# A change to a kernel

A Trainium2 kernel in Tile. Each change is traced through the code before it is run; then its result is given, and at the end why.

## The inputs

From the reference program:

~~~python
D_MODEL = 1024
BATCH = 1
SEQ = 256
DEPTH = 1
GRID_W = 64
CTX_LEN = 256
N_MIXERS = 4
N_MOD = 6
EPS = 1e-6
FFN_HIDDEN = -(-8 * D_MODEL // (3 * 256)) * 256
GLA_HEADS = 4
GLA_QK = D_MODEL // 2
GLA_VD = D_MODEL
GLA_DK = GLA_QK // GLA_HEADS
GLA_DV = GLA_VD // GLA_HEADS
GLA_RANK = 16
GLA_GATE_NORM = 16.0
GLA_CHUNK = 64
GLA_IN = 2 * GLA_QK + GLA_VD + D_MODEL + 2 * GLA_RANK
HY_SHORT = 3
HY_BANDS = 16
HY_EMB = 1 + 2 * HY_BANDS
HY_FILTER_DIM = 64
HY_DECAY_TARGET = 1e-2
HY_FAST_DECAY = 0.3
HY_SLOW_DECAY = 1.5
ML_HEADS = 4
ML_INNER = 2 * D_MODEL
ML_DH = ML_INNER // ML_HEADS
ML_BLOCK = 4
ML_NBLOCKS = ML_INNER // ML_BLOCK
ML_CONV = 3
ML_CHUNK = 64
S5_GROUP = 16
S5_GROUPS = D_MODEL // S5_GROUP
S5_STATE = 64
S5_DT_MIN = 1e-3
S5_DT_MAX = 1e-1
N_GLA = (DEPTH + 3) // N_MIXERS
N_HY = (DEPTH + 2) // N_MIXERS
N_ML = (DEPTH + 1) // N_MIXERS
N_S5 = DEPTH // N_MIXERS
CHUNK = 64
A_HEADS = 8
A_DK = 128
A_DV = 128
A_CONV = 4
A_W = A_HEADS * A_DV
B_HEADS = 16
def setup_inputs(seed=0):
    out = dict(first_inputs(seed))
    for name, value in second_inputs(seed + 1).items():
        if name != "x":
            out[name + "_2"] = value
    return out
def setup_inputs(seed=0):
    import zlib
    import numpy as np
    out = dict(_drawn_inputs(seed))
    spreads = {}
    factors = {'gla_norm_g': 5.529,
     'b_ada_2': 3.086,
     'b_gate_2': 8.0,
     'a_log_2': 5.908,
     'norm_a_2': 8.0,
     'rel_bias_2': 5.005,
     'ln1_b_2': 2.781,
     'b_conv_ffn_2': 7.932,
     'ln2_b_2': 2.849}
    for name, (base, spread) in spreads.items():
        noise = np.random.default_rng([zlib.crc32(name.encode()), seed]).standard_normal(out[name].shape)
        drawn = base * np.exp(spread * noise) if base else spread * noise
        out[name] = jnp.asarray(drawn.astype(out[name].dtype))
    for name, factor in factors.items():
        out[name] = (out[name] * factor).astype(out[name].dtype)
    return out
~~~

## The kernel

This version passes the check below. Parts that the changes do not touch are left out, as marked.

~~~python
from contextlib import ExitStack
import concourse.bass as bass
import concourse.tile as tile
from concourse import mybir
from concourse._compat import with_exitstack
F32 = mybir.dt.float32
F32R = mybir.dt.float32r
I32 = mybir.dt.int32
ACT = mybir.ActivationFunctionType
ALU = mybir.AluOpType
AX = mybir.AxisListType
PSUM = bass.MemoryType.PSUM
T = 256
D = 1024
KT = D // 128
# ... lines 16 to 25 left out
        n += w
    return out, n
COLS, NCOLS = _table(("c", 16), ("modb", 48), ("ng0", 8), ("ng2", 8), ("glag", 2), ("c2", 8), ("adab", 48),
                     ("conva", 96), ("convf", 132), ("bconvf", 44), ("norma", 1), ("alog", 8), ("dtb", 8),
# ... lines 30 to 35 stand in the diff
        self.hi = [net.t([128, 2, T], "c2", dt=F32R) for _ in range(nk // 2)]
        self.lo = [net.t([128, 2, T], "c2", dt=F32R) for _ in range(nk // 2)]
    def h(self, k, s=slice(None)):
        return self.hi[k // 2][:, k % 2, s]
    def l(self, k, s=slice(None)):
        return self.lo[k // 2][:, k % 2, s]
def tok(t):
    return slice(t * 128, t * 128 + 128)
class Net:
    def __init__(self, ctx, tc, a, dump=None):
        self.tc, self.nc, self.a, self.dump = tc, tc.nc, a, dump or {}
        self.te, self.ve, self.sc, self.gp = tc.nc.tensor, tc.nc.vector, tc.nc.scalar, tc.nc.gpsimd
        self.sb = ctx.enter_context(tc.tile_pool(name="sb", bufs=1))
        self.ps = ctx.enter_context(tc.tile_pool(name="ps", bufs=1, space=PSUM))
        self.dram = ctx.enter_context(tc.tile_pool(name="dram", bufs=1, space=bass.MemoryType.DRAM))
        self.n = 0
        self.n_split = 0
        self.share = 0
# ... lines 54 to 59 stand in the diff
    def bank(self, shape=None, tag="aux", bufs=4):
        self.n += 1
        b = self.ps.tile([128, 512], F32, name=f"{tag}_{self.n}", tag=tag, bufs=bufs)
        if shape is None:
# ... lines 64 to 73 left out
    def out(self, name, ap):
        if name in self.dump:
            self.nc.sync.dma_start(out=self.dump[name], in_=ap)
    def consts(self):
# ... lines 78 to 90 left out
        self.after = self.t([128, 128], "after")
        sel(self.after, ones, -1, 1, -1, 128)
        self.before = self.t([128, 128], "before")
# ... lines 94 to 114 left out
        for s in (1, -1):
# ... lines 116 to 119 left out
            self.mask.append(m)
# ... lines 121 to 123 left out
    def row(self, name, c):
        o, w = ROWS[name]
        r = self.t([128, 512], "c2")
        self.gp.dma_start(out=r, in_=self.a["rows"][0:1, o + c * 512:o + c * 512 + 512].partition_broadcast(128))
        return r
    def power(self, m, n):
        r = self.t([128, n], f"rsr{n}", bufs=4)
        self.gp.tensor_tensor(out=r, in0=m, in1=self.mhalf[:, 0:n], op=ALU.pow)
        return r
    def rsqrt(self, ss, scale, eps, n):
        m = self.t([128, n], f"rsm{n}", bufs=4)
        self.ve.tensor_scalar(out=m, in0=ss, scalar1=scale, scalar2=eps, op0=ALU.mult, op1=ALU.add)
        return self.power(m, n)
    def sumsq(self, x, n, out):
        j = self.t([128, 512], "junk", bufs=2)
        self.sc.activation(out=j[:, 0:n], in_=x, func=ACT.Square, accum_out=out)
    def rms(self, halves):
        s2 = self.t([128, 2], "s2", bufs=4)
        for c in range(2):
            self.sumsq(halves[c], 512, s2[:, c:c + 1])
        ss = self.t([128, 1], "ss", bufs=4)
        self.ve.tensor_tensor(out=ss, in0=s2[:, 0:1], in1=s2[:, 1:2], op=ALU.add)
        return self.rsqrt(ss, 1.0 / D, EPS, 1)
    def sigmoid_small(self, x, n, tag):
        r = self.t([128, n], tag)
        self.sc.activation(out=r, in_=x, func=ACT.Exp, scale=-1.0)
        self.ve.tensor_scalar(out=r, in0=r, scalar1=1.0, scalar2=None, op0=ALU.add)
        self.ve.reciprocal(out=r, in_=r)
# ... lines 152 to 154 left out
        self.ve.tensor_tensor(out=r, in0=r, in1=x, op=ALU.mult)
# ... lines 156 to 160 left out
    def raw_tile(self, nk, n):
        return self.t([128, nk, n], "raw")
    def raw(self, w, k0, nk, *cols):
        r = self.raw_tile(nk, sum(n for _, n in cols))
        o = 0
        for c0, n in cols:
            self.nc.sync.dma_start(
                out=r[:, :, o:o + n], in_=w[k0 * 128:(k0 + nk) * 128, c0:c0 + n].rearrange("(k p) n -> p k n", p=128))
            o += n
        return r
    def split(self, r):
        h = self.t(list(r.shape), "wh", dt=F32R)
        self.sc.copy(out=h, in_=r)
        l = self.t(list(r.shape), "wl", dt=F32R)
        self.n_split += 1
        eng = self.gp if self.share and self.n_split % self.share == 0 else self.ve
        eng.tensor_tensor(out=l, in0=r, in1=h.bitcast(F32), op=ALU.subtract)
        return h, l
    def plan(self):
        a = self.a
        out = []
        def cols(w, *first, n=512):
            for c in first:
                step = 4 if n == 512 else 8
                out.append([(w, k, step, (c, n)) for k in range(0, KT, step)])
        def rows(w, nk):
            first = nk % 4
            for k0, n in ([(0, first)] if first else []) + [(k, 4) for k in range(first, nk, 4)]:
                out.append([(w, k0, n, (c, 512)) for c in (0, 512)])
        def pairs(w):
            for c in range(0, FF, 256):
                out.append([(w, k, 4, (c, 256), (FF + c, 256)) for k in (0, 4)])
# ... lines 193 to 195 left out
        rows(a["gla_w_out"], KT)
        pairs(a["ffn_w_in"])
        rows(a["ffn_w_out"], KF)
# ... lines 199 to 206 left out
        cols(w, *(b + 3 * D + 512 * c for c in (2, 3, 0, 1)))
        rows(a["w_branch_b"], KT)
        rows(a["w_branch_a"], KT)
        rows(a["w_o"], KT)
# ... lines 211 to 216 stand in the diff
        blocks = []
        for w, k0, nk, *c in self.chunks[len(self.loaded)]:
            r = self.raw(w, k0, nk, *c)
            if r.shape[2] < 512:
                blocks.append((k0, c[0][0], *self.split(r)))
# ... lines 222 to 232 stand in the diff
            while q:
                try:
                    next(q[0])
                    break
                except StopIteration:
                    q.pop(0)
    def drain(self, q):
        while q:
            self.tick()
    def mm3(self, out, sh, sl, mh, ml, first, last):
        te = self.te
        te.matmul(out=out, lhsT=sh, rhs=mh, start=first, stop=False)
        te.matmul(out=out, lhsT=sh, rhs=ml, start=False, stop=False)
        te.matmul(out=out, lhsT=sl, rhs=mh, start=False, stop=last)
    def token_block(self, p, block, x, tt, nk=KT):
        k0, _, h, l = block
        s = tok(tt)
        for i in range(h.shape[1]):
            k = k0 + i
            self.mm3(p, x.h(k, s), x.l(k, s), h[:, i, :], l[:, i, :], k == 0, k == nk - 1)
    def by_token(self, blocks, x, n=512, apart=False):
        ps = [self.bank([128, n], "mm") for _ in range(2)]
        for t, b in ([(t, b) for t in range(2) for b in blocks] if apart else
                     [(t, b) for b in blocks for t in range(2)]):
            self.token_block(ps[t], b, x, t)
            if t or apart:
                self.tick()
        return ps
    def by_channel(self, p, blocks, x, c, m=128):
        for k0, _, h, l in blocks:
            for i in range(h.shape[1]):
                k = k0 + i
                self.mm3(p, h[:, i, c:c + m], l[:, i, c:c + m], x.h(k), x.l(k), k == 0, k == KT - 1)
    def channel_banks(self, blocks, x):
        te = self.te
        ps = [self.bank([128, 2, T], "mm") for _ in range(2)]
        for k0, _, h, l in blocks:
            for i in range(h.shape[1]):
                k = k0 + i
                for n in range(4):
                    c = slice(n * 128, n * 128 + 128)
                    p, j = ps[n // 2], n % 2
                    te.matmul(out=p[:, j, :], lhsT=h[:, i, c], rhs=x.h(k), start=k == 0 and j == 0, stop=False)
                    te.matmul(out=p[:, j, :], lhsT=h[:, i, c], rhs=x.l(k), start=False, stop=False)
                    te.matmul(out=p[:, j, :], lhsT=l[:, i, c], rhs=x.h(k), start=False,
                              stop=k == KT - 1 and j == 1)
            self.tick()
        return ps
    def channel_banks_by_token(self, blocks, x):
        out = [self.bank([128, 2, T]) for _ in range(2)]
        for t, p in enumerate(self.by_token(blocks, x, apart=True)):
            u = self.t([128, 512], "c2")
            self.sc.copy(out=u, in_=p)
            for i in range(4):
# ... lines 287 to 296 stand in the diff
                    [(b, t) for t in range(2) for b in blocks]
            for b, t in order:
                self.token_block(p[t][b[1] // 512], b, x, t, nk)
                if k == nk or t:
                    self.tick()
        for tt in range(2):
            finish(tt, p[tt])
    def modulated(self, xn, A, B, x, tt):
        s = tok(tt)
        for b in range(2):
            p = self.bank([128, 4, 128])
            tmp = self.t([128, 4, 128], "hT", bufs=3)
            for i in range(4):
                self.te.transpose(out=p[:, i, :], in_=xn[b][:, i * 128:(i + 1) * 128], identity=self.ident)
            for i in range(4):
# ... lines 312 to 314 left out
                self.ve.tensor_scalar(out=tmp[:, i, :], in0=p[:, i, :], scalar1=A[:, k:k + 1],
                                      scalar2=B[:, k:k + 1], op0=ALU.mult, op1=ALU.add)
# ... lines 317 to 320 left out
    def transposed(self, y, x, b, tt, scale):
        s = tok(tt)
# ... lines 323 to 331 left out
    def mods_first(self):
        nc, te, ve = self.nc, self.te, self.ve
        w = self.a["mod_w"]
        cs = self.cs = self.silu_small(self.col("c"), 16, "silc")
        ch = self.t([128, 16], "csh", dt=F32R)
        ve.tensor_copy(out=ch, in_=cs)
        cl = self.t([128, 16], "csl", dt=F32R)
        ve.tensor_tensor(out=cl, in0=cs, in1=ch.bitcast(F32), op=ALU.subtract)
        rows = [self.bank([2, 512], "mm") for _ in range(4)]
        for k in range(KT):
            r = self.raw_tile(4, 512)
# ... lines 343 to 351 stand in the diff
            (self.sc.copy if j % 2 else ve.tensor_copy)(out=r, in_=rows[j])
            for c in range(4):
                te.transpose(out=p[:, 4 * j + c, :], in_=r[:, c * 128:(c + 1) * 128], identity=self.ident[0:2, 0:2])
        b = self.col("modb")[:, 0:16]
        g = self.col("ng0")
        self.AB0 = []
        for z in range(2):
            A = self.t([128, 8], f"A0{z}")
            B = self.t([128, 8], f"B0{z}")
            ve.tensor_tensor(out=B, in0=p[:, 0:8, z], in1=b[:, 0:8], op=ALU.add)
            ve.tensor_tensor(out=A, in0=p[:, 8:16, z], in1=b[:, 8:16], op=ALU.add)
            ve.scalar_tensor_tensor(out=A, in0=A, scalar=1.0, in1=g, op0=ALU.add, op1=ALU.mult)
            self.AB0.append((A, B))
    def mod_unit(self, w, c0, cs, step):
        acc = self.t([128, 512], "c2")
        for k0 in (0, 4):
            r = self.raw(w, k0, 4, (c0, 512))
            for i in range(4):
                k = k0 + i
                c = cs[:, k * step:k * step + 1]
                if k == 0:
                    self.ve.tensor_scalar(out=acc, in0=r[:, i, :], scalar1=c, scalar2=None, op0=ALU.mult)
                else:
                    self.ve.scalar_tensor_tensor(out=acc, in0=r[:, i, :], scalar=c, in1=acc,
                                                 op0=ALU.mult, op1=ALU.add)
        return acc
    def mod_col(self, w, j, cs, step, bias, tag):
        m = self.t([128, 8], tag)
        for u in range(2):
            acc = self.mod_unit(w, j * D + u * 512, cs, step)
# ... lines 382 to 385 left out
            self.ve.tensor_tensor(out=m[:, c], in0=p, in1=bias[:, 8 * j + 4 * u:8 * j + 4 * u + 4], op=ALU.add)
            yield
        self.m[tag] = m
    def mod_row(self, w, j, cs, step, bias, tag, gain=None):
        g = []
        for u in range(2):
            acc = self.mod_unit(w, j * D + u * 512, cs, step)
# ... lines 393 to 395 left out
            self.ve.tensor_tensor(out=r, in0=p, in1=r, op=ALU.add)
            if gain:
                self.gp.tensor_tensor(out=r, in0=r, in1=self.row(gain, u), op=ALU.mult)
            g.append(r)
            yield
        self.m[tag] = g
    def bg(self, n=1):
        for _ in range(n):
            while self.side:
                try:
                    next(self.side[0])
                    break
                except StopIteration:
                    self.side.pop(0)
    def need(self, *tags):
        for tag in tags:
            while tag not in self.m:
                self.bg()
    def start_side(self):
        w, b = self.a["mod_w"], self.col("modb")
        c2 = self.silu_small(self.col("c2"), 8, "silc2")
        w2, b2 = self.a["w_ada"], self.col("adab")
        self.side = [
            self.mod_row(w, 2, self.cs, 2, "modb2", "g1", "ng1"),
            self.mod_col(w, 3, self.cs, 2, b, "sh1"), self.mod_col(w, 4, self.cs, 2, b, "sc1"),
            self.mod_row(w, 5, self.cs, 2, "modb5", "g2", "ng3"),
# ... lines 422 to 426 left out
    def scale_col(self, tag, gain=None):
        self.need(tag)
        A = self.t([128, 8], "A" + tag)
        if gain is None:
            self.ve.tensor_scalar(out=A, in0=self.m[tag], scalar1=1.0, scalar2=None, op0=ALU.add)
# ... lines 432 to 442 stand in the diff
            ve.tensor_scalar(out=xn, in0=xin[c], scalar1=r, scalar2=None, op0=ALU.mult)
            p = self.bank([128, 4, 128])
            for i in range(4):
# ... lines 446 to 452 stand in the diff
            for j in range(2):
                k = 2 * i + j
                self.sc.activation(out=x.h(k), in_=u[:, j, :], func=ACT.Identity,
                                   scale=A[:, k:k + 1], bias=B[:, k:k + 1])
                self.ve.tensor_scalar(out=u[:, j, :], in0=u[:, j, :], scalar1=A[:, k:k + 1],
                                      scalar2=B[:, k:k + 1], op0=ALU.mult, op1=ALU.add)
            self.ve.tensor_tensor(out=x.lo[i], in0=u, in1=x.hi[i].bitcast(F32), op=ALU.subtract)
        return x
    def log_decays(self, p, g, z):
        te, ve, sc, gp = self.te, self.ve, self.sc, self.gp
        a = self.t([33, T], "glr", bufs=2)
        gp.memset(a[32:33, :], 1.0)
        sc.copy(out=a[0:32, :], in_=p)
        for t in range(2):
            for d in range(2):
                yield
                p = self.bank()
                te.matmul(out=p, lhsT=a[:, tok(t)], rhs=self.wg[d])
# ... lines 471 to 476 left out
    def context_keys(self, g, kc, kend):
        te, ve, sc = self.te, self.ve, self.sc
        for t in range(2):
            for d in range(2):
                yield
# ... lines 482 to 490 left out
                kend[d, t] = x
    def gla_scores(self, g, q, k, qm, diag, off):
        te, ve, sc, gp = self.te, self.ve, self.sc, self.gp
        km, E = {}, {}
        for t in range(2):
            both = []
            for d in range(2):
                qm[d, t] = self.t([128, 4, 128], "c2")
                km[d, t] = self.t([128, 4, 128], "c2")
                E[d, t] = self.t([128, 3, 4], "ecol", bufs=4)
                last = 127 if d == 0 else 0
                for i in range(2):
                    yield
# ... lines 504 to 508 left out
                    eq = self.t([128, 2, 130], "eq", bufs=2)
                    ek = self.t([128, 2, 128], "ek", bufs=2)
                    sc.activation(out=eq, in_=p, func=ACT.Exp, scale=1.0 / 16)
                    sc.activation(out=ek, in_=p[:, :, 0:128], func=ACT.Exp, scale=-1.0 / 16)
                    ve.tensor_tensor(out=qm[d, t][:, hs, :], in0=eq[:, :, 0:128], in1=q[i][:, :, tok(t)], op=ALU.mult)
                    ve.tensor_tensor(out=km[d, t][:, hs, :], in0=ek, in1=k[i][:, :, tok(t)], op=ALU.mult)
# ... lines 515 to 518 left out
                yield
                p = self.bank([128, 4, 128])
                for h in range(4):
                    te.matmul(out=p[:, h, :], lhsT=km[d, t][:, h, :], rhs=qm[d, t][:, h, :])
# ... lines 523 to 525 left out
                both.append(x)
            gp.tensor_tensor(out=both[0], in0=both[0], in1=both[1], op=ALU.add)
            diag.append(both[0])
        for d in range(2):
            t0, t1 = (0, 1) if d == 0 else (1, 0)
            yield
            def scale(v, t, n):
                ve.tensor_tensor(out=v, in0=v, in1=self.wide(E[d, t][:, n, :], 128), op=ALU.mult)
            scale(km[d, t0], t0, 1)
            scale(qm[d, t0], t0, 0)
            scale(qm[d, t1], t1, 0)
            yield
# ... lines 538 to 558 stand in the diff
            p = self.bank([128, 2, 256])
            for i in range(2):
# ... lines 561 to 567 stand in the diff
            r2 = self.rsqrt(ss, 1.0 / 256, EPS, 2)
            for i in range(2):
                u = y[t, c][:, i * 256:(i + 1) * 256]
                ve.scalar_tensor_tensor(out=u, in0=p[:, i, :], scalar=r2[:, i:i + 1], in1=u,
                                        op0=ALU.mult, op1=ALU.mult)
            yield
            p = self.bank([128, 4, 128])
            s = tok(t)
            for i in range(4):
                te.transpose(out=p[:, i, :], in_=y[t, c][:, i * 128:(i + 1) * 128], identity=self.ident)
            for i in range(4):
                k = 4 * c + i
                gc = gcol[:, i % 2:i % 2 + 1]
# ... lines 581 to 595 stand in the diff
        for d in range(2):
            gp.dma_start(out=self.wg[d], in_=self.a["gla_gate"][:, d * 512:(d + 1) * 512])
# ... lines 598 to 604 stand in the diff
            side.append(self.log_decays(p, g, z))
        b = self.take()
        qk = []
        for n, s in enumerate((1.0, 128.0 ** -0.5)):
            if n:
                b = self.take()
            u = []
            for p in self.channel_banks(b, xl):
                u.append(self.t([128, 2, T], "c2"))
# ... lines 614 to 620 stand in the diff
                    sc.copy(out=kc[-1], in_=p)
        side.append(self.context_keys(g, kc, kend))
        side.append(self.gla_scores(g, qk[1], qk[0], qm, diag, off))
        for c in range(2):
            for t, p in enumerate(self.by_token(self.take(), xl)):
# ... lines 626 to 644 stand in the diff
        for c in range(2):
            y = self.t([128, 512], "c2")
            self.ve.scalar_tensor_tensor(out=y, in0=p[c], scalar=r, in1=g[c], op0=ALU.mult, op1=ALU.mult)
            self.ve.tensor_tensor(out=self.x[tt][c], in0=self.x[tt][c], in1=y, op=ALU.add)
    def ffn_up(self, x, act):
        out = X(self, KF)
        for c in range(KF // 2):
            b = self.take()
            ps = self.channel_banks(b, x) if c else self.channel_banks_by_token(b, x)
# ... lines 654 to 657 left out
    def first(self):
        ve = self.ve
        y = self.gla()
        A = self.scale_col("sc1", self.col("ng2"))
        self.need("g1", "sh1")
        x = X(self, KT)
        def finish(tt, p):
            self.add_normed(tt, p, self.m["g1"])
            for c in range(2):
                self.out(f"lat1{tt}{c}", self.x[tt][c])
            r = self.rms(self.x[tt])
            xn = [self.t([128, 512], "c2") for _ in range(2)]
# ... lines 670 to 676 stand in the diff
            ve.tensor_tensor(out=s, in0=s, in1=u, op=ALU.mult)
            return s
        s = self.ffn_up(x, act)
        self.need("g2", "sh2")
        A2 = self.scale_col("sc2")
        x2 = X(self, KT)
        def finish2(tt, p):
            self.add_normed(tt, p, self.m["g2"])
            for c in range(2):
                self.out(f"lat2{tt}{c}", self.x[tt][c])
            self.modulated(self.x[tt], A2, self.m["sh2"], x2, tt)
        self.project(s, KF, finish2)
        return x2
    def delta_gates(self, ps):
        ve, sc, te = self.ve, self.sc, self.te
        ea = self.t([128, 8], "ea")
        sc.activation(out=ea, in_=self.col("alog"), func=ACT.Exp)
        G = []
        for t in range(2):
            ba = self.t([128, 16], "ba", bufs=2)
            ve.tensor_copy(out=ba, in_=ps[t])
            beta = self.sigmoid_small(ba[:, 0:8], 8, f"beta{t}")
            a = self.t([128, 8], f"a{t}")
            ve.tensor_tensor(out=a, in0=ba[:, 8:16], in1=self.col("dtb"), op=ALU.add)
            u = self.t([128, 8], "sp_u", bufs=2)
            sc.activation(out=u, in_=a, func=ACT.Abs)
            sc.activation(out=u, in_=u, func=ACT.Exp, scale=-1.0)
            z = self.t([128, 8], "sp_z", bufs=2)
            ve.tensor_scalar(out=z, in0=u, scalar1=2.0, scalar2=None, op0=ALU.add)
            ve.reciprocal(out=z, in_=z)
            ve.tensor_tensor(out=z, in0=z, in1=u, op=ALU.mult)
            w = self.t([128, 8], "sp_w", bufs=2)
            ve.tensor_tensor(out=w, in0=z, in1=z, op=ALU.mult)
            p = self.t([128, 8], "sp_p", bufs=2)
            ve.tensor_scalar(out=p, in0=w, scalar1=1.0 / 15, scalar2=1.0 / 13, op0=ALU.mult, op1=ALU.add)
            for n in (11, 9, 7, 5, 3, 1):
                ve.tensor_tensor(out=p, in0=p, in1=w, op=ALU.mult)
                ve.tensor_scalar(out=p, in0=p, scalar1=1.0 / n, scalar2=None, op0=ALU.add)
            ve.tensor_tensor(out=p, in0=p, in1=z, op=ALU.mult)
            ve.tensor_scalar(out=a, in0=a, scalar1=0.0, scalar2=None, op0=ALU.max)
            ve.scalar_tensor_tensor(out=p, in0=p, scalar=2.0, in1=a, op0=ALU.mult, op1=ALU.add)
            g = self.t([128, 8], f"dg{t}")
            ve.scalar_tensor_tensor(out=g, in0=p, scalar=-1.0, in1=ea, op0=ALU.mult, op1=ALU.mult)
            half = self.t([128, 8], f"hb{t}")
            ve.tensor_scalar(out=half, in0=beta, scalar1=0.5, scalar2=None, op0=ALU.mult)
            x = dict(g=g, beta=beta, half=half)
            p = self.bank([128, 2, 8])
            te.matmul(out=p[:, 0, :], lhsT=self.upto, rhs=g)
            te.matmul(out=p[:, 1, :], lhsT=self.after, rhs=g)
            e = self.t([128, 2, 8], f"de{t}")
            sc.activation(out=e, in_=p, func=ACT.Exp)
            nb = self.t([128, 8], f"nb{t}")
            ve.scalar_tensor_tensor(out=nb, in0=e[:, 0, :], scalar=-1.0, in1=beta, op0=ALU.mult, op1=ALU.mult)
            x.update(eb=e[:, 0, :], end=e[:, 1, :], nb=nb)
            G.append(x)
        return G
    def conv_a(self, p, i):
        ve, sc = self.ve, self.sc
        w = self.col("conva")
        y = self.t([128, 2, T], "c2")
        for j in range(2):
            o = 4 * (i + j)
            sc.activation(out=y[:, j, :], in_=p[:, j, :], func=ACT.Copy, scale=w[:, o + 3:o + 4])
            for d in (1, 2, 3):
                ve.scalar_tensor_tensor(out=y[:, j, d:], in0=p[:, j, :T - d], scalar=w[:, o + 3 - d:o + 4 - d],
                                        in1=y[:, j, d:], op0=ALU.mult, op1=ALU.add)
        th = self.t([128, 2, T], "c2")
        sc.activation(out=th, in_=y, func=ACT.Tanh, scale=0.5)
        ve.scalar_tensor_tensor(out=y, in0=th, scalar=1.0, in1=y, op0=ALU.add, op1=ALU.mult)
        return y
    def head_T(self, y, hg, t):
        p = self.bank([128, 4, 128])
        for i in range(4):
            self.te.transpose(out=p[:, i, :], in_=y[2 * hg + i // 2][:, i % 2, tok(t)], identity=self.ident)
        return p
    def delta_keys(self, k, hg, t, G, K):
        ve, sc, te, gp = self.ve, self.sc, self.te, self.gp
        p = self.head_T(k, hg, t)
        ss = self.t([128, 4], "kss", bufs=2)
# ... lines 756 to 759 left out
        ve.tensor_tensor(out=kn, in0=p, in1=self.wide(r, 128), op=ALU.mult)
        gs = self.t([128, 4, 128], "c2")
        for i in range(4):
            h = 4 * hg + i
            gp.tensor_scalar(out=gs[:, i, :], in0=self.after, scalar1=G["g"][:, h:h + 1], scalar2=None, op0=ALU.mult)
        yield
# ... lines 766 to 769 left out
        sc.copy(out=kT, in_=p)
        p = self.bank([128, 4, 128])
        te.matmul(out=p, lhsT=self.upto, rhs=gs)
        dec = self.t([128, 4, 128], "c2")
        sc.activation(out=dec, in_=p, func=ACT.Exp)
        gp.affine_select(out=dec, in_=dec, pattern=[[0, 4], [-1, 128]], compare_op=ALU.is_ge, fill=0.0,
                         base=0, channel_multiplier=1)
        yield
        p = self.each(kT, kT)
        A = gs
        for i in range(4):
            h = 4 * hg + i
            ve.scalar_tensor_tensor(out=A[:, i, :], in0=p[:, i, :], scalar=G["beta"][:, h:h + 1], in1=dec[:, i, :],
# ... lines 783 to 785 left out
        yield
# ... lines 787 to 790 left out
        sc.copy(out=AT, in_=p)
        K[hg, t] = dict(kn=kn, kT=kT, dec=dec, AT=AT)
    def delta_solve(self, K):
        ve, gp = self.ve, self.gp
        while len(K) < 4:
            yield
# ... lines 797 to 802 left out
        yield
        yield
        u = self.t([128, 64], "sU", bufs=2)
# ... lines 806 to 814 left out
        ve.tensor_copy(out=Tt, in_=Tm.rearrange("p i j -> p j i"))
# ... lines 816 to 824 left out
        ve, sc, te, gp = self.ve, self.sc, self.te, self.gp
        while (hg, t) not in K or not self.blocks:
# ... lines 827 to 853 left out
        self.ve.tensor_tensor(out=bv[hg, t], in0=p, in1=self.wide(G["half"][:, 4 * hg:4 * hg + 4], 128), op=ALU.mult)
        yield
    def delta_scores(self, q, hg, t, K, sT):
        te = self.te
        while (hg, t) not in K:
# ... lines 859 to 864 left out
        self.ve.tensor_tensor(out=s, in0=p, in1=s, op=ALU.mult)
# ... lines 866 to 870 left out
        self.sc.copy(out=sT[hg, t], in_=p)
    def query_norms(self, q, hg, qss):
# ... lines 873 to 882 left out
        for t in range(2):
            self.ve.tensor_scalar(out=qss[t][:, 4 * hg:4 * hg + 4], in0=p[:, t, :], scalar1=128 * EPS,
                                  scalar2=128 * EPS * 4 * EPS, op0=ALU.mult, op1=ALU.add)
# ... lines 886 to 890 left out
    def delta_out(self, q, K, bv, sT, hg, G, qss, o):
        ve, sc = self.ve, self.sc
        while not all("U" in K.get((hg, t), ()) and (hg, t) in bv and (hg, t) in sT for t in range(2)):
            yield
        hs = slice(4 * hg, 4 * hg + 4)
        vn = self.t([128, 4, 128], "c2")
        sc.copy(out=vn, in_=self.each(K[hg, 0]["U"], bv[hg, 0]))
        kd = K[hg, 0]["kn"]
        self.gp.tensor_tensor(out=kd, in0=kd, in1=self.wide(G[0]["end"][:, hs], 128), op=ALU.mult)
        yield
        S = self.t([128, 4, 128], "c2")
        sc.copy(out=S, in_=self.each(kd, vn))
        for t in range(2):
            if t:
                yield
                p = self.each(K[hg, 1]["kT"], S)
                r = bv[hg, 1]
                for i in range(4):
                    ve.scalar_tensor_tensor(out=r[:, i, :], in0=p[:, i, :], scalar=G[1]["nb"][:, 4 * hg + i:4 * hg + i + 1],
                                            in1=r[:, i, :], op0=ALU.mult, op1=ALU.add)
                yield
# ... lines 912 to 914 left out
                for i in range(4):
                    self.te.matmul(out=p[:, i, :], lhsT=q[2 * hg + i // 2][:, i % 2, tok(1)], rhs=S[:, i, :])
                qs = self.t([128, 4, 128], "c2")
                ve.tensor_tensor(out=qs, in0=p, in1=self.wide(G[1]["eb"][:, hs], 128), op=ALU.mult)
                yield
            p = self.each(sT[hg, t], vn)
            ot = self.t([128, 4, 128], "c2")
            if t:
                ve.tensor_tensor(out=ot, in0=p, in1=qs, op=ALU.add)
            else:
                sc.copy(out=ot, in_=p)
            ms = self.t([128, 4], "oms", bufs=2)
            for i in range(4):
                self.sumsq(ot[:, i, :], 128, ms[:, i:i + 1])
            m = self.t([128, 4], "omm", bufs=2)
            ve.scalar_tensor_tensor(out=m, in0=ms, scalar=1.0 / 128, in1=qss[t][:, hs], op0=ALU.mult, op1=ALU.add)
# ... lines 931 to 933 left out
    def delta_gated(self, o, z, nw, t, hg, xa):
        while (t, hg) not in o:
            yield
        y = o[t, hg].rearrange("p a b -> p (a b)")
        self.gp.tensor_tensor(out=y, in0=y, in1=z, op=ALU.mult)
        yield
        self.out(f"oz{t}{hg}", y)
        self.transposed(y, xa, hg, t, nw)
    def attention(self, qT, kT, v, half, t, x):
        ve, sc, te = self.ve, self.sc, self.te
        nk = t + 1
        n = 128 * nk
        nh = 4 // nk
        o = self.t([128, 8, 64], "c2")
        for hs in ([h0 + 2 * i for i in range(nh)] for h0 in (0, 1, 4, 5)[:2 * nk]):
# ... lines 949 to 951 left out
            yield
            p = self.bank([128, nh, n])
            ps = slice(64 * (hs[0] % 2), 64 * (hs[0] % 2) + 64)
            for i, h in enumerate(hs):
                c = h // 2
                te.matmul(out=p[:, i, :], lhsT=qT[c // 2][ps, c % 2, tok(t)], rhs=kT[c // 2][ps, c % 2, 0:n])
            ve.scalar_tensor_tensor(out=b, in0=p, scalar=0.125, in1=b, op0=ALU.mult, op1=ALU.add)
            mx = self.t([128, nh], f"amax{nh}", bufs=2)
            ve.tensor_reduce(out=mx, in_=b, axis=AX.X, op=ALU.max, negate=True)
            sm = self.t([128, nh], f"asum{nh}", bufs=2)
# ... lines 962 to 965 left out
            yield
            p = self.bank([128, 4, 128])
            for i in range(nh):
                for k in range(nk):
                    te.transpose(out=p[:, i * nk + k, :], in_=b[:, i, k * 128:(k + 1) * 128], identity=self.ident)
            e = self.t([128, 4, 128], "c2")
            sc.copy(out=e, in_=p)
            yield
            p = self.bank([128, nh, 64])
            for i, h in enumerate(hs):
                for k in range(nk):
                    te.matmul(out=p[:, i, :], lhsT=e[:, i * nk + k, :], rhs=v[k][:, h * 64:(h + 1) * 64],
                              start=k == 0, stop=k == nk - 1)
            ve.tensor_tensor(out=o[:, hs[0]:hs[-1] + 1:2, :], in0=p, in1=self.wide(sm, 64), op=ALU.mult)
        yield
# ... lines 981 to 983 left out
    def layer_norm(self, x):
        ve = self.ve
        st = self.t([128, 2, 6], "bnst", bufs=2)
        for c in range(2):
            ve.bn_stats(out=st[:, c, :], in_=x[c])
        mv = self.t([128, 2], "bnmv", bufs=2)
        ve.bn_aggr(out=mv, in_=st)
# ... lines 991 to 993 left out
    def residual(self, tt, p, g):
        for c in range(2):
            y = self.t([128, 512], "c2")
            self.ve.tensor_tensor(out=y, in0=p[c], in1=g[c], op=ALU.mult)
            self.ve.scalar_tensor_tensor(out=self.x[tt][c], in0=self.x[tt][c], scalar=ALPHA, in1=y,
                                         op0=ALU.mult, op1=ALU.add)
    def second(self, x):
        ve, sc, te, gp = self.ve, self.sc, self.te, self.gp
# ... lines 1002 to 1006 left out
        self.dA = d[:, 0:128 * 128].rearrange("g (i j) -> g i j", i=128)
        self.dA_diag = bass.AP(tensor=d.tensor, offset=d.offset, ap=[[step, 128], [128, 16], [1, 16]])
        self.dT = [dram.tile([128, 256], F32, name=f"dT{n}") for n in range(2)]
        self.dT_rows = [d.rearrange("(g b) (i j) -> (b i) g j", b=8, i=16) for d in self.dT]
# ... lines 1011 to 1033 stand in the diff
            for t in range(2):
                (d0, d1)[t].append(self.delta_keys(k, hg, t, G[t], K))
        def queries(q, hg):
            self.q = q
            if hg == 0:
                d0.append(self.delta_solve(K))
            d1.append(self.query_norms(q, hg, qss))
            for t in range(2):
                d1.append(self.delta_scores(q, hg, t, K, sT))
        def values(v, hg):
            for t in range(2):
                d1.append(self.delta_values(v, hg, t, G[t], bv))
            if hg:
                for hg in range(2):
                    for t in range(2):
                        (d0, d1)[t].append(self.delta_levels(hg, t, K))
                for hg in range(2):
                    (d0, d1)[hg].append(self.delta_out(self.q, K, bv, sT, hg, G, qss, o))
        qkv(1, keys)
        qkv(0, queries)
        qkv(2, values)
        xb = X(self, KT)
        for half in range(2):
# ... lines 1057 to 1068 stand in the diff
                (at0, at1)[t].append(self.attention(*qk, vb, half, t, xb))
        gate_z(1, False)
        xa = X(self, KT)
        for c in range(2):
            for t in range(2):
                (d0, d1)[t].append(self.delta_gated(o, zs[t, c], nw, t, c, xa))
# ... lines 1075 to 1081 stand in the diff
                th[t, c] = u
        def gated(n):
            def finish(t, p):
                for c in range(2):
                    u = th[t, 2 * n + c]
                    ve.scalar_tensor_tensor(out=u, in0=u, scalar=1.0, in1=p[c], op0=ALU.add, op1=ALU.mult)
            return finish
        self.drain(at0)
        self.drain(at1)
        self.project(xb, KT, gated(1))
        self.drain(d0)
        self.drain(d1)
        self.project(xa, KT, gated(0))
        xm = X(self, KT)
        for t in range(2):
            for c in range(2):
                u = th[t, c]
                gp.tensor_tensor(out=u, in0=u, in1=th[t, 2 + c], op=ALU.add)
# ... lines 1100 to 1104 left out
        ve.tensor_scalar(out=B, in0=self.m["sc3"], scalar1=1.0, scalar2=None, op0=ALU.add)
        ve.tensor_tensor(out=B, in0=B, in1=self.col("ln1b"), op=ALU.mult)
        ve.tensor_tensor(out=B, in0=B, in1=self.m["sh3"], op=ALU.add)
        x2 = X(self, KT)
        def finish(tt, p):
            self.residual(tt, p, self.m["g3"])
            self.layer_norm(self.x[tt])
            self.modulated(self.x[tt], A, B, x2, tt)
        self.project(xm, KT, finish)
        for c in range(2):
            lg, lb = self.row("ln1g", c), self.row("ln1b", c)
            for tt in range(2):
                xc = self.x[tt][c]
                gp.tensor_tensor(out=xc, in0=xc, in1=lg, op=ALU.mult)
                gp.tensor_tensor(out=xc, in0=xc, in1=lb, op=ALU.add)
                self.out(f"x1{tt}{c}", xc)
        wc, bc = self.col("convf"), self.col("bconvf")
        def act(g, u, i):
            ys = []
            for z, p in ((0, g), (1, u)):
                y = self.t([128, 2, T], "c2")
                for j in range(2):
# ... lines 1127 to 1129 left out
                    for d in (1, 2):
                        ve.scalar_tensor_tensor(out=y[:, j, d:], in0=p[:, j, :T - d],
                                                scalar=wc[:, 3 * n + 2 - d:3 * n + 3 - d], in1=y[:, j, d:],
                                                op0=ALU.mult, op1=ALU.add)
                ys.append(y)
# ... lines 1135 to 1139 left out
        rows = [(self.row("ln2g", c), self.row("ln2b", c)) for c in range(2)]
        def finish2(tt, p):
            self.residual(tt, p, self.m["g4"])
            self.layer_norm(self.x[tt])
            for c in range(2):
                xc = self.x[tt][c]
                ve.tensor_tensor(out=xc, in0=xc, in1=rows[c][0], op=ALU.mult)
                ve.tensor_tensor(out=xc, in0=xc, in1=rows[c][1], op=ALU.add)
                self.nc.sync.dma_start(out=self.a["out"][tok(tt), c * 512:(c + 1) * 512], in_=xc)
        self.project(s, KF, finish2)
@with_exitstack
def block_kernel(ctx: ExitStack, tc: tile.TileContext, a, dump=None):
    n = Net(ctx, tc, a, dump)
# ... lines 1153 to 1155 left out
def layout(i):
# ... lines 1157 to 1169 left out
        "c2": col(i["c_2"][0]), "adab": col(adab), "conva": taps(i["conv_a_2"][0]),
# ... lines 1171 to 1174 left out
    rows = {
# ... lines 1176 to 1179 left out
    wg, bg = i["gla_w_gate"][0], i["gla_b_gate"][0]
    zero = np.zeros_like(wg[0])
    gate = np.concatenate([np.concatenate([wg[0], zero], axis=1), np.concatenate([zero, wg[1]], axis=1),
                           bg.reshape(1, -1)], axis=0)
# ... lines 1184 to 1188 left out
    levels.append(j // 16 == k // 16)
    out = {
        "cols": np.concatenate([cols[k] for k in COLS], axis=1),
        "rows": np.concatenate([rows[k] for k in ROWS]).reshape(1, -1),
# ... lines 1193 to 1195 left out
        "x": i["x"][0], "ctx": i["ctx"][0],
# ... lines 1197 to 1218 left out
~~~

## The check

Each version is built for the chip and then run in the instruction-level simulator with its race detector on. The run must end, and the outputs must be finite and agree with the reference within bounds. A version can fail by a data race, a semaphore race, a deadlock, NaN or inf, wrong values, a read of memory that it has not written, or a refusal by the build. The simulator fills memory that was never written with NaN and refuses most reads of bytes that still belong to an earlier tile. Tile gives a tile its slot at its first write; tiles of one tag take their slots in the order in which the code first writes them, while other ready work may be reordered; a deadlock over slots is found when the kernel is built.

## Change 1, to the kernel above

~~~diff
--- before.py
+++ after.py
@@ -30,6 +30,7 @@
                      ("ln1g", 8), ("ln1b", 8))
 ROWS, NROWS = _table(("modb2", D), ("modb5", D), ("ng1", D), ("ng3", D), ("adab2", D), ("adab5", D),
                      ("ln1g", D), ("ln1b", D), ("ln2g", D), ("ln2b", D), ("bgate", 2 * D))
+RATES = (1, 0.4, 0.2, 1)
 TAGS = {"c2": 51, "raw": 4, "wh": 5, "wl": 5}
 class X:
     def __init__(self, net, nk):
@@ -54,6 +55,7 @@
         self.m = {}
         self.side = []
         self.tasks = []
+        self.done = set()
     def t(self, shape, tag, bufs=1, dt=F32):
         self.n += 1
         return self.sb.tile(shape, dt, name=f"{tag}_{self.n}", tag=tag, bufs=TAGS.get(tag, bufs))
@@ -211,6 +213,7 @@
         pairs(a["w_up"])
         rows(a["w_down"], KF)
         self.chunks, self.loaded, self.pos = out, [], 0
+        self.rate, self.credit = 0, 0
     def load_chunk(self):
         if len(self.loaded) == len(self.chunks):
             return
@@ -222,11 +225,14 @@
             else:
                 blocks += [(k0 + j, c[0][0], *self.split(r[:, j:j + 2, :])) for j in range(0, nk, 2)]
         self.loaded.append(blocks)
-    def take(self, side=1):
-        while len(self.loaded) <= self.pos + 1 < len(self.chunks) + 1 and len(self.loaded) < len(self.chunks):
+    def take(self):
+        while len(self.loaded) < min(self.pos + 2, len(self.chunks)):
             self.load_chunk()
         self.pos += 1
-        self.bg(side)
+        self.credit += self.rate
+        while self.credit >= 1:
+            self.bg()
+            self.credit -= 1
         return self.loaded[self.pos - 1]
     def tick(self):
         for q in list(self.tasks):
@@ -287,10 +293,12 @@
                 self.te.transpose(out=out[i // 2][:, i % 2, tok(t)], in_=u[:, i * 128:(i + 1) * 128],
                                   identity=self.ident)
         return out
-    def project(self, x, nk, finish):
+    def project(self, x, nk, finish, wait={}):
         p = [[self.bank([128, 512], "mm") for _ in range(2)] for _ in range(2)]
         k = 0
         while k < nk:
+            while k in wait and wait[k] not in self.done:
+                self.tick()
             blocks = self.take()
             k += sum(b[2].shape[1] for b in blocks) // 2
             order = [(b, t) for b in blocks for t in range(2)] if k < nk else \
@@ -343,9 +351,13 @@
             nc.sync.dma_start(out=r.rearrange("p a b -> p (a b)"), in_=w[k * 128:(k + 1) * 128, 0:2048])
             ks = slice(2 * k, 2 * k + 2)
             for j in (0, 2):
-                h, l = self.split(r[:, j:j + 2, :])
+                h, l = self.split(r[:, j:j + 2, :]) if k % 2 else (None, None)
                 for i in range(2):
-                    self.mm3(rows[j + i], ch[:, ks], cl[:, ks], h[:, i, :], l[:, i, :], k == 0, k == KT - 1)
+                    if k % 2:
+                        self.mm3(rows[j + i], ch[:, ks], cl[:, ks], h[:, i, :], l[:, i, :], False, k == KT - 1)
+                    else:
+                        te.matmul(out=rows[j + i], lhsT=cs[:, ks], rhs=r[:, j + i, :], start=k == 0, stop=False)
+            yield
         p = self.bank([128, 16, 2])
         for j in range(4):
             r = self.t([2, 512], "c2")
@@ -432,11 +444,8 @@
         else:
             self.ve.scalar_tensor_tensor(out=A, in0=self.m[tag], scalar=1.0, in1=gain, op0=ALU.add, op1=ALU.mult)
         return A
-    def normed_T(self, src, tt, buf):
+    def normed_T(self, xin, tt, buf):
         ve = self.ve
-        xin = [self.t([128, 512], "c2") for _ in range(2)]
-        for c in range(2):
-            self.nc.scalar.dma_start(out=xin[c], in_=src[tok(tt), c * 512:(c + 1) * 512])
         r = self.rms(xin)
         for c in range(2):
             xn = self.t([128, 512], "c2")
@@ -446,7 +455,6 @@
                 self.te.transpose(out=p[:, i, :], in_=xn[:, i * 128:(i + 1) * 128], identity=self.ident)
             for j in range(2):
                 ve.tensor_copy(out=buf[2 * c + j][:, :, tok(tt)], in_=p[:, 2 * j:2 * j + 2, :])
-        return xin
     def modulated_T(self, buf, A, B):
         x = X(self, KT)
         for i, u in enumerate(buf):
@@ -538,21 +546,21 @@
             off.append(self.t([128, 4, 128], "c2"))
             sc.copy(out=off[d], in_=self.each(km[d, t0], qm[d, t1]))
             scale(qm[d, t1], t0, 2)
-    def gla_heads(self, c, kend, vc, v, qm, diag, off, y, yT):
-        te, ve, sc = self.te, self.ve, self.sc
-        S = []
+    def gla_states(self, c, kend, vc, S):
         for i in range(2):
             h = 2 * c + i
             p = self.bank([128, 2, 256])
             for d in range(2):
                 for t in range(2):
-                    te.matmul(out=p[:, d, :], lhsT=kend[d, t][:, h * 128:(h + 1) * 128],
-                              rhs=vc[t][:, i * 256:(i + 1) * 256], start=t == 0, stop=t == 1)
-            S.append(self.t([128, 2, 256], "c2"))
-            ve.tensor_copy(out=S[i], in_=p)
+                    self.te.matmul(out=p[:, d, :], lhsT=kend[d, t][:, h * 128:(h + 1) * 128],
+                                   rhs=vc[t][:, i * 256:(i + 1) * 256], start=t == 0, stop=t == 1)
+            S[h] = self.t([128, 2, 256], "c2")
+            self.ve.tensor_copy(out=S[h], in_=p)
             for d in range(2):
-                self.out(f"s{d}{h}", S[i][:, d, :])
-            yield
+                self.out(f"s{d}{h}", S[h][:, d, :])
+            yield
+    def gla_heads(self, c, S, v, qm, diag, off, y, yT):
+        te, ve, sc = self.te, self.ve, self.sc
         gcol = self.col("glag")
         for t in range(2):
             ss = self.t([128, 2], "ss2", bufs=2)
@@ -561,7 +569,7 @@
                 h = 2 * c + i
                 vs = slice(i * 256, i * 256 + 256)
                 terms = [(diag[t][:, h, :], v[t][:, vs]), (off[1 - t][:, h, :], v[1 - t][:, vs])]
-                terms += [(qm[d, t][:, h, :], S[i][:, d, :]) for d in range(2)]
+                terms += [(qm[d, t][:, h, :], S[h][:, d, :]) for d in range(2)]
                 for n, (l, r) in enumerate(terms):
                     te.matmul(out=p[:, i, :], lhsT=l, rhs=r, start=n == 0, stop=n == 3)
                 self.sumsq(p[:, i, :], 256, ss[:, i:i + 1])
@@ -581,15 +589,30 @@
                 sc.activation(out=yT.h(k, s), in_=p[:, i, :], func=ACT.Copy, scale=gc)
                 ve.scalar_tensor_tensor(out=yT.l(k, s), in0=p[:, i, :], scalar=gc,
                                         in1=yT.h(k, s).bitcast(F32), op0=ALU.mult, op1=ALU.subtract)
+        self.done.add(f"gla{c}")
     def gla(self):
         sc, gp = self.sc, self.gp
-        self.x = []
-        raws = []
+        nc = self.nc
         bufs = [[self.t([128, 2, T], "c2") for _ in range(4)] for _ in range(2)]
-        self.x = [self.normed_T(self.a["x"], t, bufs[0]) for t in range(2)]
-        self.mods_first()
+        xin = {}
+        mods = self.mods_first()
+        for k in range(KT):
+            if k in (1, 2, 6, 7):
+                z, t = k // 4, k % 4 - (1 if k < 4 else 2)
+                src = self.a["ctx" if z else "x"]
+                xin[z, t] = [self.t([128, 512], "c2") for _ in range(2)]
+                for c in range(2):
+                    nc.sync.dma_start(out=xin[z, t][c], in_=src[tok(t), c * 512:(c + 1) * 512])
+            next(mods)
+            if k in (3, 4):
+                self.normed_T(xin[0, k - 3], k - 3, bufs[0])
         for t in range(2):
-            self.normed_T(self.a["ctx"], t, bufs[1])
+            self.normed_T(xin[1, t], t, bufs[1])
+        next(mods, None)
+        self.x = [xin[0, t] for t in range(2)]
+        self.load_chunk()
+        self.load_chunk()
+        self.rate = RATES[0]
         xl, xc = (self.modulated_T(bufs[z], *self.AB0[z]) for z in range(2))
         self.start_side()
         self.wg = [self.t([33, 512], "c2") for _ in range(2)]
@@ -598,7 +621,7 @@
         side = []
         self.tasks = [side]
         g, kend, qm, diag, off, y = {}, {}, {}, [], [], {}
-        b = self.take(0)
+        b = self.take()
         for z, x in ((0, xl), (1, xc)):
             p = self.bank([32, T], "mm")
             self.by_channel(p, b, x, 0, m=32)
@@ -614,7 +637,6 @@
                 sc.mul(out=u[-1], in_=p, mul=s)
             qk.append(u)
             if n == 0:
-                self.bg()
                 kc = []
                 for p in self.by_token(b, xc):
                     kc.append(self.t([128, 512], "c2"))
@@ -626,19 +648,19 @@
                 y[t, c] = self.t([128, 512], "c2")
                 sc.activation(out=y[t, c], in_=p, func=ACT.Silu)
         yT = X(self, KT)
+        S = {}
         for c in range(2):
             b = self.take()
-            vv = []
             for x in (xc, xl):
                 u = []
                 for p in self.by_token(b, x):
                     u.append(self.t([128, 512], "c2"))
                     sc.copy(out=u[-1], in_=p)
-                vv.append(u)
-                self.bg()
-            self.drain(side)
-            side.append(self.gla_heads(c, kend, *vv, qm, diag, off, y, yT))
-        self.drain(side)
+                if x is xc:
+                    self.bg(RATES[3])
+                    side.append(self.gla_states(c, kend, u, S))
+                else:
+                    side.append(self.gla_heads(c, S, u, qm, diag, off, y, yT))
         return yT
     def add_normed(self, tt, p, g):
         r = self.rms(p)
@@ -670,7 +692,8 @@
             for c in range(2):
                 ve.tensor_scalar(out=xn[c], in0=self.x[tt][c], scalar1=r, scalar2=None, op0=ALU.mult)
             self.modulated(xn, A, self.m["sh1"], x, tt)
-        self.project(y, KT, finish)
+        self.project(y, KT, finish, {0: "gla0", 4: "gla1"})
+        self.rate = RATES[1]
         def act(g, u, _):
             s = self.t([128, 2, T], "c2")
             self.sc.activation(out=s, in_=g, func=ACT.Silu)
@@ -1011,23 +1034,24 @@
         self.blocks = []
         d0, d1, at0, at1 = [], [], [], []
         self.tasks = [d0, d1, at0, at1]
+        self.rate = RATES[2]
         nw = self.t([128, 1], "nw")
         ve.tensor_scalar(out=nw, in0=self.col("norma"), scalar1=0.5, scalar2=None, op0=ALU.mult)
         zs = {}
         def gate_z(c, early):
-            for t, p in enumerate(self.by_token(self.take(0), x, apart=early)):
+            for t, p in enumerate(self.by_token(self.take(), x, apart=early)):
                 z = self.t([128, 512], "c2")
                 sc.activation(out=z, in_=p, func=ACT.Tanh, scale=0.5)
                 ve.scalar_tensor_tensor(out=z, in0=z, scalar=1.0, in1=p, op0=ALU.add, op1=ALU.mult)
                 zs[t, c] = z
         gate_z(0, True)
-        G = self.delta_gates(self.by_token(self.take(0), x, 16))
+        G = self.delta_gates(self.by_token(self.take(), x, 16))
         K, bv, sT, o = {}, {}, {}, {}
         qss = [self.t([128, 8], f"qss{t}") for t in range(2)]
         def qkv(n, then):
             y = []
             for c in range(2):
-                for b, p in enumerate(self.channel_banks(self.take(0), x)):
+                for b, p in enumerate(self.channel_banks(self.take(), x)):
                     y.append(self.conv_a(p, n * 8 + c * 4 + b * 2))
                 then(y, c)
         def keys(k, hg):
@@ -1057,12 +1081,12 @@
             qk = []
             for n in range(2):
                 y = []
-                for p in self.channel_banks(self.take(0), x):
+                for p in self.channel_banks(self.take(), x):
                     y.append(self.t([128, 2, T], "c2"))
                     sc.copy(out=y[-1], in_=p)
                 qk.append(y)
             vb = []
-            for p in self.by_token(self.take(0), x):
+            for p in self.by_token(self.take(), x):
                 vb.append(self.t([128, 512], "c2"))
                 sc.copy(out=vb[-1], in_=p)
             for t in range(2):
@@ -1075,7 +1099,7 @@
         th = {}
         for c in (2, 3, 0, 1):
             r = self.row("bgate", c)
-            for t, p in enumerate(self.by_token(self.take(0), x)):
+            for t, p in enumerate(self.by_token(self.take(), x)):
                 u = self.t([128, 512], "c2")
                 ve.tensor_tensor(out=u, in0=p, in1=r, op=ALU.add)
                 sc.activation(out=u, in_=u, func=ACT.Tanh, scale=0.5)
~~~

### Trace

**Step 1. The diff in order.**
- `RATES`, `self.done`, `self.rate`, `self.credit`: Python bookkeeping.
- `take`: new loop bound; side work paced by credit.
- `project`: `wait` dict that ticks before `take`.
- `mods_first`: becomes a generator; even `k` uses one fp32 matmul on raw weights, odd `k` keeps `mm3`; four "mm" banks.
- `normed_T`: receives loaded tiles instead of loading; tag "c2".
- `gla_heads` loses its state part to `gla_states`, with dict `S`.
- `gla`: new load order on the sync queue, two early `load_chunk` calls, no `drain`.
- `first`: wait `{0: "gla0", 4: "gla1"}`, rate 0.4.
- `second`: rate 0.2, `take(0)` becomes `take()`.

**Step 2. `take`.** The old test `len(loaded) <= pos + 1 < len(chunks) + 1` with `len(loaded) < len(chunks)` amounts to `len(loaded) < min(pos + 2, len(chunks))` for every pos below the chunk count. At pos 0 two chunks are wanted, and the two early calls already supplied them. Loading is unchanged, only sooner. All printed calls with an argument are rewritten. `self.rate` is zeroed in `plan`, which must have run before `load_chunk` since that reads `self.chunks`; the call to `plan` is not printed.

**Step 3. The generator's trips.** Does the tail ever run? `next(mods)` is called eight times. The first runs the prologue and k=0, the eighth runs k=7 and stops at `yield`. `next(mods, None)` runs the tail, sets `self.AB0`, and the default swallows StopIteration. `modulated_T` reads `AB0` afterwards, and `start_side` reads `self.cs`, set on the first trip.

**Step 4. Accumulation in `rows`.** For each of four banks: k=0 is an fp32 matmul with `start=True`; k=1 is three float32r matmuls with first False; k=2 has `start=False`; k=7 ends with `last` True. Each bank holds one group, so no second start can clear its written bits, which the Trainium skill's PSUM page says a first matmul clears for the whole bank and written quadrants. Operands are paired alike: `cs` and `r` are both fp32, `ch` and `h` both float32r. Output is 512 fp32, one bank. `h, l` are None only on even k, where they are unused. `cs[:, ks]` is [128, 2], the same partition shape as `ch[:, ks]`. The fp32 product needs no hi/lo correction, so the value stays right.

**Step 5. Inputs in `gla`.** k=1: z=0, t=1-1=0. k=2: t=1. k=6: z=1, t=2-2=0. k=7: t=3-2=1. `normed_T` at k=3 and k=4 reads `xin[0, 0]` and `xin[0, 1]`, both written by DMA earlier in code; the ctx pair is read after the loop. All four keys exist before use. `normed_T` writes `xn` and `buf`, not `xin`, so `self.x` holds the raw input as before. Its transposes use "aux" banks, apart from the four "mm" banks held by `rows`: no bank-slot cycle.

**Step 6. Early chunks and "wh".** Could two early chunks block "wh" (5 slots)? mods splits are consumed by their own matmuls, already emitted. Chunk 0 feeds `by_channel(..., m=32)` and a 512-wide chunk takes four splits; chunk 0's plan line is left out. Whatever its width, these two chunks were loaded before the first take's matmuls in the old order too, and those matmuls need `x` tiles that do not come from "wh".

**Step 7. The side queue.** Order in `side`: log_decays twice, context_keys, gla_scores, gla_states 0, gla_heads 0, gla_states 1, gla_heads 1. `tick` advances only `q[0]`, so each generator finishes before the next begins. Hence `kend`, `qm`, `diag`, `off` are full before the states and heads read them; `S[h]` for h=2c, 2c+1 is written by `S[h] = self.t(...)` and `tensor_copy` before `S[h][:, d, :]` is read. `u` is rebound per `x`, and each generator keeps its own list. Removing `drain` loses no ordering here.

**Step 8. `project` reads `yT`.** `gla` now returns before the heads have finished. `while k in wait and wait[k] not in self.done: self.tick()` at k=0 ticks until gla_heads 0 ends with `self.done.add`. The first take covers 2 columns by 4 k: sum 8, halved 4, so k=4 and "gla1" is tested before the second. `c=0` wrote k 0..3 of `yT`, `c=1` 4..7. `self.tasks` is still `[side]`, so the loop ends. Nothing unwritten is read.

**Step 9. Side pacing.** Can a mod be missing when used? The printed generators yield two units each; the `w_ada` entries are left out, but six modulations would make ten generators, 20 units. In `gla`: 7 takes plus 2 `bg(RATES[3])` gives 9, so g1, sh1, sc1 are done. Two project takes give 11. Then 11 ffn pairs and 6 down chunks at 0.4 give 6.8 credit: 17. In `second`, credit 0.8 plus 0.2 per take yields the last three units by about take 11 or 12, before the bgate takes and before `self.m["sc3"]` is read. `need` covers the earlier tags. Float drift shifts this by one take at most.

**Step 10. "c2" slots (51).** Without `drain`, can the pool lock up? At the take for c=1, taking only 4 yields per log_decays: x 4, y 4, g1 and g2 with transients about 6, xl 8, xc 8, kend 4, qm 4, km 4, diag 2, v 4: about 48. In the xc pass `off` is added, but xc frees as soon as its already emitted matmuls end, then q, k and km are gone. At the end: x 4, y 4, gates 4, kend 4, qm 4, diag 2, off 2, v 8, S 4, yT 8 is 44. Several bodies are left out, so extra yields could push scores later; this total is approximate and close to the limit. In `second` a unit adds about one transient `acc` over the gate tiles held before, while the later gates now arrive later.

**Step 11. Weighing.** No wrong read, bank clash or illegal operand follows from the printed lines. The riskiest new access is `project` reading `yT` without the final `drain`, closed by the `wait` loop and `self.done.add`. The residual risk is a "c2" slot deadlock in `gla` at the build. The forecast is that the version passes.

Verdict before the run: it passes the check (chance of passing: 80 in 100).

### Result

The version passed the check.

## Why change 1 passed

A near version read memory that it had not written, or went out of bounds:

~~~text
RuntimeError: Attempt to read data for sbuf tensor c2_268_1210 (id: 228) accessed memory that's potentially conflicting with
  - c2_208_961 (line 60, id: 181)
~~~

From that version to this one:

~~~diff
--- before.py
+++ after.py
@@ -56,4 +56,5 @@
         self.side = []
         self.tasks = []
+        self.done = set()
     def t(self, shape, tag, bufs=1, dt=F32):
         self.n += 1
@@ -297,6 +298,6 @@
         k = 0
         while k < nk:
-            if k in wait:
-                self.drain(wait[k])
+            while k in wait and wait[k] not in self.done:
+                self.tick()
             blocks = self.take()
             k += sum(b[2].shape[1] for b in blocks) // 2
@@ -589,4 +590,5 @@
                 ve.scalar_tensor_tensor(out=yT.l(k, s), in0=p[:, i, :], scalar=gc,
                                         in1=yT.h(k, s).bitcast(F32), op0=ALU.mult, op1=ALU.subtract)
+        self.done.add(f"gla{c}")
     def gla(self):
         sc, gp = self.sc, self.gp
@@ -691,5 +693,5 @@
                 ve.tensor_scalar(out=xn[c], in0=self.x[tt][c], scalar1=r, scalar2=None, op0=ALU.mult)
             self.modulated(xn, A, self.m["sh1"], x, tt)
-        self.project(y, KT, finish, {4: self.tasks[0]})
+        self.project(y, KT, finish, {0: "gla0", 4: "gla1"})
         self.rate = RATES[1]
         def act(g, u, _):
~~~

`project` in `first` is the easiest place to break. `gla` no longer ends with `self.drain(side)`, so it returns `yT` while `gla_heads` for either half may still sit unfinished in `side`. `gla_heads` writes `yT.h(k, s)` and `yT.l(k, s)` for `k = 4 * c + i`: half 0 fills k 0 to 3, half 1 fills k 4 to 7. `token_block` reads `x.h(k, s)` at once for the chunk taken.

The passing call `{0: "gla0", 4: "gla1"}` with `while k in wait and wait[k] not in self.done: self.tick()` runs the generators until `self.done.add(f"gla{c}")`, which is the last statement of `gla_heads`. So each write stands ahead of its read in the code, and Tile can order them.

The near version had only `{4: self.tasks[0]}`. It drained before k 4, but the chunk for k 0 to 3 was read with nothing making half 0 finish first. Its run stopped on a read of `c2_268_1210` in bytes that may belong to `c2_208_961`. The message does not say which tile that is; a `yT` tile that `gla_heads` for half 0 had not yet written in full is likely. The deciding rule, no reading of bytes that still belong to an earlier tile, is the checker's.

On a chip. No chip run of this version is shown, and a pass in the simulator leaves that open.

The trace in hindsight. The forecast was right. Step 8 decided it: the k=0 wait, the first take bringing k to 4, and the second wait before the next take; the near run fits it. Step 9 leaves something out: a tag enters `self.m` only on the call after a generator's second yield, so with 10 generators the last tag needs a 21st `bg` call. At rate 0.2, after 17 calls and 0.8 credit, that falls at take 16 of `second`, the first `bgate` take, still ahead of the last projection. Steps 6, 9 and 10 rested partly on left-out lines. The pass settles the "c2" slot doubt of step 10 and the missing-tag doubt of step 9 for this build.

To carry over. When a final drain is replaced by waits at points inside the consumer loop, check that every chunk, the first one included, has a wait on the generator that writes exactly the tiles this chunk reads.
